# A change to a kernel

A Trainium2 kernel in Tile. Each change is traced through the code before it is run; then its result is given, and at the end why.

## The inputs

From the reference program:

~~~python
D_MODEL = 1024
BATCH = 1
SEQ = 1024
DEPTH = 1
NSA_HEADS = 8
NSA_KV_HEADS = 2
HEAD_DIM = 64
CMP_BLOCK = 32
CMP_STRIDE = 16
CMP_HIDDEN = 256
SEL_BLOCK = 64
N_SEL = 16
WINDOW = 512
Q_BLOCK = 64
FORCE_BONUS = 1e3
NEG_INF = -1e30
ROPE_THETA = 500000.0
ROPE_DIM = HEAD_DIM // 4
SSM_WIDTH = D_MODEL // 2
SSM_GROUP = 16
SSM_GROUPS = SSM_WIDTH // SSM_GROUP
SSM_STATE = 64
D_FF = 4 * D_MODEL
EPS = 1e-6
NSA_WIDTH = NSA_HEADS * HEAD_DIM
KV_WIDTH = NSA_KV_HEADS * HEAD_DIM
SPLITS = (NSA_WIDTH, 6 * KV_WIDTH, 3 * NSA_HEADS, SSM_WIDTH, 2 * D_MODEL)
IN_WIDTH = sum(SPLITS)
kernel_name = "hybrid_nsa_s5_gated_block"
~~~

The reference program's inputs, by name, type and shape:

~~~text
x: float32 [1, 1024, 1024]
norm_mix_g: float32 [1, 1024]
w_in: float32 [1, 1024, 3864]
cmp_pe: float32 [1, 32, 64]
cmp_k_w1: float32 [1, 2048, 256]
cmp_k_w2: float32 [1, 256, 64]
cmp_v_w1: float32 [1, 2048, 256]
cmp_v_w2: float32 [1, 256, 64]
ssm_lam_re: float32 [1, 32, 64]
ssm_lam_im: float32 [1, 32, 64]
ssm_log_step: float32 [1, 32]
ssm_b_re: float32 [1, 32, 64, 16]
ssm_b_im: float32 [1, 32, 64, 16]
ssm_c_re: float32 [1, 32, 16, 64]
ssm_c_im: float32 [1, 32, 16, 64]
ssm_d: float32 [1, 512]
w_attn_branch: float32 [1, 512, 1024]
w_ssm_val: float32 [1, 512, 1024]
w_ssm_gate: float32 [1, 512, 1024]
w_out: float32 [1, 1024, 1024]
norm_mlp_g: float32 [1, 1024]
w_up: float32 [1, 1024, 4096]
w_down: float32 [1, 4096, 1024]
norm_final_g: float32 [1024]
~~~

## The kernel

This version passes the check below.

~~~python
import math
from contextlib import ExitStack
import numpy as np
import concourse.bass as bass
import concourse.tile as tile
from concourse import mybir
from concourse.masks import make_identity
from concourse._compat import with_exitstack
F32 = mybir.dt.float32
F32R = mybir.dt.float32r
AF = mybir.ActivationFunctionType
ALU = mybir.AluOpType
AX = mybir.AxisListType
PSUM = bass.MemoryType.PSUM
DRAM = bass.MemoryType.DRAM
P = 128
S = 1024
D = 1024
NB = 8
KD = 8
NG = 32
QW = 524
NEG = -1e30
EPS = 1e-6
GELU_C = math.sqrt(2.0 / math.pi)
INV2PI = 1.0 / (2.0 * math.pi)
MAGIC = 12582912.0
PI2 = (6.28125, 1.9350051879882812e-3, 3.0199159819567529e-7)
PI_LO = 3.1415925
def f32(ap):
    return ap.bitcast(F32)
@with_exitstack
def hybrid_block(ctx: ExitStack, tc: tile.TileContext, a: dict, out: bass.AP, dbg=None):
    nc = tc.nc
    V, A, G, T = nc.vector, nc.scalar, nc.gpsimd, nc.tensor
    cpool = ctx.enter_context(tc.tile_pool(name="cpool", bufs=1))
    dram = ctx.enter_context(tc.tile_pool(name="scratch", bufs=1, space=DRAM))
    oppool = ctx.enter_context(tc.tile_pool(name="oppool", bufs=8))
    ident = cpool.tile([P, P], F32, name="ident")
    make_identity(nc, ident)
    identr = cpool.tile([P, P], F32R, name="identr")
    V.tensor_copy(identr, ident)
    g_mix = cpool.tile([P, KD], F32, name="g_mix")
    g_mlp = cpool.tile([P, KD], F32, name="g_mlp")
    neghalf = cpool.tile([P, 1], F32, name="neghalf")
    G.memset(neghalf, -0.5)
    def dtile(shape, name):
        return dram.tile(list(shape), F32, name=name)
    u_d = [dtile([P, 8, P], f"u_d{i}") for i in range(4)]
    y_d = [dtile([8, P, P], f"y_d{i}") for i in range(4)]
    kv_d = [dtile([P, 2, 512], f"kv_d{i}") for i in range(2)]
    qkv_d = [[dtile([P, QW], f"qkv_d{g}_{b}") for b in range(NB)] for g in range(2)]
    at_d = [dtile([P, S], f"at_d{i}") for i in range(4)]
    mg_d = [dtile([P, S], f"mg_d{i}") for i in range(16)]
    sb_d = [dtile([P, S], f"sb_d{i}") for i in range(8)]
    def operand(name):
        return oppool.tile([P, 2, S], F32R, name=name, tag="opT")
    def weights(pool, src, n, hi=None, lo=None):
        raw = pool.tile([P, n], F32, name="raw", tag="raw", bufs=nbuf[0])
        nc.sync.dma_start(raw, src)
        w = pool.tile([P, 2, n], F32R, name="w", tag="w", bufs=nbuf[1])
        (hi or A.copy)(w[:, 0, :], raw)
        (lo or V.tensor_tensor)(w[:, 1, :], raw, f32(w[:, 0, :]), op=ALU.subtract)
        return w
    def mm3(ps, pairs, first=True, last=True):
        n = len(pairs)
        for i, (wh, wl, xh, xl) in enumerate(pairs):
            T.matmul(ps, lhsT=wh, rhs=xh, start=first and i == 0, stop=False)
            T.matmul(ps, lhsT=wl, rhs=xh, start=False, stop=False)
            T.matmul(ps, lhsT=wh, rhs=xl, start=False, stop=last and i == n - 1)
    def rms_rows(pool, xb, jtag, jb):
        junk = pool.tile([P, D], F32, name="junk", tag=jtag, bufs=jb)
        ss = pool.tile([P, 2], F32, name="ss", tag="ss")
        A.activation(junk, xb, AF.Square, accum_out=ss[:, 0:1])
        V.tensor_scalar(ss[:, 1:2], ss[:, 0:1], 1.0 / D, EPS, op0=ALU.mult, op1=ALU.add)
        rstd = pool.tile([P, 1], F32, name="rstd", tag="rstd")
        G.tensor_tensor(rstd, ss[:, 1:2], neghalf, op=ALU.pow)
        return rstd
    def transpose_norm(pool, ppool, xs4, gain, dst, half):
        for k in range(KD):
            pt = ppool.tile([P, 512], F32, name="pt", tag="d")
            for j in range(4):
                T.transpose(pt[:, j * P:(j + 1) * P], xs4[j][:, k * P:(k + 1) * P], ident)
            sl = slice(half * 512, half * 512 + 512)
            A.activation(dst[k][:, 0, sl], pt, AF.Copy, scale=gain[:, k:k + 1])
            V.scalar_tensor_tensor(dst[k][:, 1, sl], pt, gain[:, k:k + 1], f32(dst[k][:, 0, sl]),
                                   op0=ALU.mult, op1=ALU.subtract)
    kvc = cpool.tile([P, 2, 2, 64], F32R, name="kvc")
    vcc = cpool.tile([64, 2, 2, 64], F32R, name="vcc")
    wp_ctx = ExitStack()
    wpool = wp_ctx.enter_context(tc.tile_pool(name="wpool", bufs=1))
    nbuf = [2, 4]
    hT = [operand(f"hT{k}") for k in range(KD)]
    with ExitStack() as st1:
        dps = st1.enter_context(tc.tile_pool(name="dps", bufs=3, space=PSUM))
        sps = st1.enter_context(tc.tile_pool(name="sps", bufs=5, space=PSUM))
        sp = st1.enter_context(tc.tile_pool(name="sp", bufs=1))
        tp = st1.enter_context(tc.tile_pool(name="tp", bufs=2))
        nc.sync.dma_start(g_mix, a["g_mix"])
        nc.sync.dma_start(g_mlp, a["g_mlp"])
        for half in range(2):
            xs4 = []
            for j in range(4):
                xb = tp.tile([P, D], F32, name="xb", tag="pb", bufs=10)
                nc.sync.dma_start(xb, a["x"][(half * 4 + j) * P:(half * 4 + j + 1) * P, :])
                rstd = rms_rows(tp, xb, "t4", 2)
                xs = tp.tile([P, D], F32, name="xs", tag="pb", bufs=10)
                V.tensor_scalar(xs, xb, rstd, None, op0=ALU.mult)
                xs4.append(xs)
            transpose_norm(tp, dps, xs4, g_mix, hT, half)
        def sc(name, n=NG):
            return sp.tile([P, n], F32, name=name)
        lre, lim, lst = sc("lre"), sc("lim"), sc("lst")
        nc.scalar.dma_start(lre, a["lam_re"])
        nc.scalar.dma_start(lim, a["lam_im"])
        nc.scalar.dma_start(lst, a["log_step"])
        bX, bY = (tp.tile([P, 512], F32, name=n, tag="pb", bufs=10) for n in ("bX", "bY"))
        cR, cI = (sc(n, 512) for n in ("cR", "cI"))
        nc.scalar.dma_start(bX, a["b_ri"])
        nc.scalar.dma_start(bY, a["b_ir"])
        nc.scalar.dma_start(cR, a["c_re"])
        nc.scalar.dma_start(cI, a["c_im"])
        dT = sp.tile([16, NG], F32, name="dT")
        nc.scalar.dma_start(dT, a["d_skip"])
        cidx = sp.tile([P, P], F32, name="cidx")
        G.iota(cidx, pattern=[[1, P]], base=0, channel_multiplier=0, allow_small_or_imprecise_dtypes=True)
        def tt(o, x, y, op):
            V.tensor_tensor(o, x, y, op=op)
        def reduce_angle(y, x, n):
            V.tensor_scalar(n, x, INV2PI, MAGIC, op0=ALU.mult, op1=ALU.add)
            V.tensor_scalar(n, n, -MAGIC, None, op0=ALU.add)
            V.scalar_tensor_tensor(y, n, -PI2[0], x, op0=ALU.mult, op1=ALU.add)
            V.scalar_tensor_tensor(y, n, -PI2[1], y, op0=ALU.mult, op1=ALU.add)
            V.scalar_tensor_tensor(y, n, -PI2[2], y, op0=ALU.mult, op1=ALU.add)
            V.tensor_scalar(y, y, PI_LO, -PI_LO, op0=ALU.min, op1=ALU.max)
        step, la, th, nn, sn, cs1, tmp, tmp2 = (sc(n) for n in ("step", "la", "th", "nn", "sn", "cs1", "tmp", "tmp2"))
        A.activation(step, lst, AF.Exp)
        tt(la, lre, step, ALU.mult)
        tt(th, lim, step, ALU.mult)
        reduce_angle(th, th, nn)
        A.activation(sn, th, AF.Sin)
        A.activation(tmp, th, AF.Sin, scale=0.5)
        tt(tmp, tmp, tmp, ALU.mult)
        V.tensor_scalar(cs1, tmp, -2.0, None, op0=ALU.mult)
        em = sc("em")
        V.tensor_scalar(tmp, la, 1.0 / 64.0, None, op0=ALU.mult)
        V.tensor_scalar(em, tmp, 1.0 / 720.0, 1.0 / 120.0, op0=ALU.mult, op1=ALU.add)
        for cf in (1.0 / 24.0, 1.0 / 6.0, 0.5, 1.0):
            tt(em, em, tmp, ALU.mult)
            V.tensor_scalar(em, em, cf, None, op0=ALU.add)
        tt(em, em, tmp, ALU.mult)
        for _ in range(6):
            V.scalar_tensor_tensor(em, em, 2.0, em, op0=ALU.add, op1=ALU.mult)
        er, rr, phi = sc("er"), sc("rr"), sc("phi")
        V.tensor_scalar(er, em, 1.0, None, op0=ALU.add)
        tt(rr, er, er, ALU.mult)
        tt(rr, rr, rr, ALU.mult)
        tt(rr, rr, rr, ALU.mult)
        V.tensor_scalar(phi, th, 8.0, None, op0=ALU.mult)
        reduce_angle(phi, phi, nn)
        pr = sp.tile([P, 9, NG], F32, name="pr")
        pi = sp.tile([P, 9, NG], F32, name="pi")
        G.memset(pr[:, 0, :], 1.0)
        G.memset(pi[:, 0, :], 0.0)
        qre, qim = sc("qre"), sc("qim")
        V.scalar_tensor_tensor(qre, cs1, 1.0, em, op0=ALU.add, op1=ALU.mult)
        tt(qre, qre, cs1, ALU.add)
        tt(qim, er, sn, ALU.mult)
        V.tensor_scalar(pr[:, 1, :], qre, 1.0, None, op0=ALU.add)
        V.tensor_copy(pi[:, 1, :], qim)
        for t in range(2, 9):
            tt(tmp, pr[:, t - 1, :], pr[:, 1, :], ALU.mult)
            tt(tmp2, pi[:, t - 1, :], pi[:, 1, :], ALU.mult)
            tt(pr[:, t, :], tmp, tmp2, ALU.subtract)
            tt(tmp, pr[:, t - 1, :], pi[:, 1, :], ALU.mult)
            tt(tmp2, pi[:, t - 1, :], pr[:, 1, :], ALU.mult)
            tt(pi[:, t, :], tmp, tmp2, ALU.add)
        den, fre, fim, frs, fis = (sc(n) for n in ("den", "fre", "fim", "frs", "fis"))
        tt(den, lre, lre, ALU.mult)
        tt(tmp, lim, lim, ALU.mult)
        tt(den, den, tmp, ALU.add)
        V.reciprocal(den, den)
        tt(fre, qre, lre, ALU.mult)
        tt(tmp, qim, lim, ALU.mult)
        tt(fre, fre, tmp, ALU.add)
        tt(fre, fre, den, ALU.mult)
        tt(fim, qim, lre, ALU.mult)
        tt(tmp, qre, lim, ALU.mult)
        tt(fim, fim, tmp, ALU.subtract)
        tt(fim, fim, den, ALU.mult)
        lo, hi = slice(0, 64), slice(64, 128)
        V.tensor_scalar(frs[lo], fre[lo], -1.0, None, op0=ALU.mult)
        V.tensor_copy(frs[hi], fre[hi])
        V.tensor_scalar(fis[lo], fim[lo], -1.0, None, op0=ALU.mult)
        V.tensor_copy(fis[hi], fim[hi])
        B1 = sp.tile([P, NG, 16], F32, name="B1")
        B2 = sp.tile([P, NG, 16], F32, name="B2")
        bt_ = tp.tile([P, NG, 16], F32, name="bt_", tag="t4")
        def bc(x):
            return x.unsqueeze(2).to_broadcast([P, NG, 16])
        bX3 = bX.rearrange("p (g c) -> p g c", c=16)
        bY3 = bY.rearrange("p (g c) -> p g c", c=16)
        tt(B1, bX3, bc(fre), ALU.mult)
        tt(bt_, bY3, bc(fis), ALU.mult)
        tt(B1, B1, bt_, ALU.add)
        tt(B2, bY3, bc(frs), ALU.mult)
        tt(bt_, bX3, bc(fim), ALU.mult)
        tt(B2, B2, bt_, ALU.subtract)
        a1 = sp.tile([P, 9, NG], F32, name="a1")
        a2 = sp.tile([P, 9, NG], F32, name="a2")
        V.tensor_copy(a1[lo], pr[lo])
        V.tensor_scalar(a1[hi], pi[hi], -1.0, None, op0=ALU.mult)
        V.tensor_scalar(a2[lo], pi[lo], -1.0, None, op0=ALU.mult)
        V.tensor_scalar(a2[hi], pr[hi], -1.0, None, op0=ALU.mult)
        rvr = sp.tile([P, 8, NG], F32, name="rvr")
        rvi = sp.tile([P, 8, NG], F32, name="rvi")
        for t in range(8):
            G.tensor_copy(rvr[:, 7 - t, :], pr[:, t, :])
            G.tensor_copy(rvi[:, 7 - t, :], pi[:, t, :])
        cR3 = cR.rearrange("p (g c) -> p g c", c=16)
        cI3 = cI.rearrange("p (g c) -> p g c", c=16)
        ddiag = sp.tile([16, NG, 16], F32, name="ddiag")
        V.tensor_tensor(ddiag, dT.unsqueeze(2).to_broadcast([16, NG, 16]),
                        ident[0:16, 0:16].unsqueeze(1).to_broadcast([16, NG, 16]), op=ALU.mult)
        def u_unit(i):
            w = weights(wpool, a["w_u"][i], S)
            ust = tp.tile([P, 8, P], F32, name="ust", tag="ust", bufs=1)
            for h in range(2):
                ps = dps.tile([P, 512], F32, name="ps_u", tag="d")
                mm3(ps, [(w[:, 0, k * P:(k + 1) * P], w[:, 1, k * P:(k + 1) * P],
                          hT[k][:, 0, h * 512:h * 512 + 512], hT[k][:, 1, h * 512:h * 512 + 512]) for k in range(KD)])
                A.copy(ust[:, :, h * 64:h * 64 + 64], ps.rearrange("p (c s) -> p s c", s=8))
            nc.sync.dma_start(u_d[i], ust)
        def kv_unit(i):
            w = weights(wpool, a["w_kvc"][i], S)
            kst = tp.tile([P, 2, 512], F32, name="kst", tag="ust", bufs=1)
            for h in range(2):
                ps = dps.tile([P, 512], F32, name="ps_k", tag="d")
                mm3(ps, [(w[:, 0, k * P:(k + 1) * P], w[:, 1, k * P:(k + 1) * P],
                          hT[k][:, 0, h * 512:h * 512 + 512], hT[k][:, 1, h * 512:h * 512 + 512]) for k in range(KD)])
                A.copy(kst[:, :, h * 256:h * 256 + 256], ps.rearrange("p (m r) -> p r m", r=2))
            nc.sync.dma_start(kv_d[i], kst)
        def qkv_group(g):
            ws = [weights(wpool, a["w_qkv"][g, j], 2 * QW) for j in range(4)]
            for b in range(NB):
                stg = tp.tile([P, QW], F32, name="stg", tag="stg")
                ps0 = dps.tile([P, 262], F32, name="ps_a", tag="d")
                ps1 = dps.tile([P, 262], F32, name="ps_b", tag="d")
                for k in range(KD):
                    w = ws[k // 2]
                    o = (k % 2) * QW
                    xh, xl = hT[k][:, 0, b * P:(b + 1) * P], hT[k][:, 1, b * P:(b + 1) * P]
                    f, l = k == 0, k == KD - 1
                    for c, ps in ((0, ps0), (262, ps1)):
                        wh, wl = w[:, 0, o + c:o + c + 262], w[:, 1, o + c:o + c + 262]
                        T.matmul(ps, lhsT=xh, rhs=wh, start=f, stop=False)
                        T.matmul(ps, lhsT=xh, rhs=wl, start=False, stop=False)
                        T.matmul(ps, lhsT=xl, rhs=wh, start=False, stop=l)
                A.copy(stg[:, 0:262], ps0)
                A.copy(stg[:, 262:524], ps1)
                nc.sync.dma_start(qkv_d[g][b], stg)
        def s5_prep(bt):
            gs = slice(bt * 8, bt * 8 + 8)
            x = tp.tile([P, 8, P], F32, name="ang", tag="t4")
            V.tensor_tensor(x, phi[:, gs].unsqueeze(2).to_broadcast([P, 8, P]),
                            cidx.unsqueeze(1).to_broadcast([P, 8, P]), op=ALU.mult)
            n = tp.tile([P, 8, P], F32, name="angn", tag="t4")
            reduce_angle(x, x, n)
            sinT = tp.tile([P, 8, P], F32, name="sinT", tag="pb", bufs=10)
            cosT = tp.tile([P, 8, P], F32, name="cosT", tag="pb", bufs=10)
            A.activation(sinT, x, AF.Sin)
            A.activation(n, x, AF.Sin, scale=0.5)
            V.tensor_tensor(n, n, n, op=ALU.mult)
            V.tensor_scalar(cosT, n, -2.0, 1.0, op0=ALU.mult, op1=ALU.add)
            def c4(c3):
                return c3[:, gs, :].unsqueeze(2).to_broadcast([P, 8, 9, 16])
            def p4(t3, n=9):
                return t3[:, :, gs].rearrange("p t g -> p g t").unsqueeze(3).to_broadcast([P, 8, n, 16])
            vv = tp.tile([P, 8, 9, 16], F32, name="vv", tag="vv", bufs=1)
            vt = tp.tile([P, 8, 9, 16], F32, name="vt", tag="t4")
            V.tensor_tensor(vv, c4(cR3), p4(a1), op=ALU.mult)
            V.tensor_tensor(vt, c4(cI3), p4(a2), op=ALU.mult)
            V.tensor_tensor(vv, vv, vt, op=ALU.add)
            vw = tp.tile([P, 8, 8, 16], F32, name="vw", tag="pb", bufs=10)
            A.copy(vw[0:64], vv[64:128, :, 1:9, :])
            A.activation(vw[64:128], vv[0:64, :, 1:9, :], AF.Copy, scale=-1.0)
            def r4(t3):
                return t3[:, :, gs].rearrange("p t g -> p g t").unsqueeze(2).to_broadcast([P, 8, 16, 8])
            wq = tp.tile([P, 8, 16, 8], F32, name="wq", tag="t4")
            wq2 = tp.tile([P, 8, 16, 8], F32, name="wq2", tag="t4")
            V.tensor_tensor(wq, B1[:, gs, :].unsqueeze(3).to_broadcast([P, 8, 16, 8]), r4(rvr), op=ALU.mult)
            V.tensor_tensor(wq2, B2[:, gs, :].unsqueeze(3).to_broadcast([P, 8, 16, 8]), r4(rvi), op=ALU.mult)
            V.tensor_tensor(wq, wq, wq2, op=ALU.add)
            w1 = tp.tile([P, 8, P], F32, name="w1s", tag="pb", bufs=10)
            w2 = tp.tile([P, 8, P], F32, name="w2s", tag="pb", bufs=10)
            for h in range(2):
                pw = sps.tile([P, 4, P], F32, name="pw", tag="s")
                for j in range(4):
                    T.transpose(pw[:, j, :], wq[:, h * 4 + j, :, :].rearrange("p c s -> p (c s)"), ident)
                hs = slice(h * 4, h * 4 + 4)
                A.copy(w1[:, hs, :], pw)
                A.copy(w2[:, hs, 0:64], pw[:, :, 64:128])
                A.activation(w2[:, hs, 64:128], pw[:, :, 0:64], AF.Copy, scale=-1.0)
            krow = tp.tile([16, 8, 8, 16], F32, name="krow", tag="pb", bufs=10)
            for h in range(2):
                pk = sps.tile([16, 4, P], F32, name="pk", tag="s")
                for j in range(4):
                    g = h * 4 + j
                    T.matmul(pk[:, j, :], lhsT=B1[:, bt * 8 + g, :],
                             rhs=vv[:, g, 0:8, :].rearrange("p t c -> p (t c)"), start=True, stop=True)
                A.copy(krow[:, h * 4:h * 4 + 4, :, :], pk.rearrange("p g (t c) -> p g t c", c=16))
            V.tensor_tensor(krow[:, :, 0, :], krow[:, :, 0, :], ddiag[:, gs, :], op=ALU.add)
            tz = tp.tile([P, 8, 8, 16], F32, name="tz", tag="pb", bufs=10)
            G.memset(tz, 0.0)
            tzv = tz.rearrange("(i s) g t c -> i s g t c", s=8)
            for s in range(8):
                nc.gpsimd.dma_start(tzv[:, s, :, s:8, :], krow[:, :, 0:8 - s, :])
            return sinT, cosT, vv, vw, w1, w2, tz
        def s5_main(bt, tabs):
            sinT, cosT, vv, vw, w1, w2, tz = tabs
            U = tp.tile([P, 8, P], F32, name="U", tag="pb", bufs=10)
            nc.sync.dma_start(U, u_d[bt].rearrange("(g i) s c -> (i s) g c", i=16))
            cG = tp.tile([P, 8, P + 1], F32, name="cG", tag="pb", bufs=10)
            sG = tp.tile([P, 8, P + 1], F32, name="sG", tag="pb", bufs=10)
            G.memset(cG[:, :, 0:1], 0.0)
            G.memset(sG[:, :, 0:1], 0.0)
            for h in range(2):
                hs = slice(h * 4, h * 4 + 4)
                p1 = sps.tile([P, 4, P], F32, name="p1", tag="s")
                p2 = sps.tile([P, 4, P], F32, name="p2", tag="s")
                for j in range(4):
                    g = h * 4 + j
                    T.matmul(p1[:, j, :], lhsT=w1[:, g, :], rhs=U[:, g, :], start=True, stop=True)
                    T.matmul(p2[:, j, :], lhsT=w2[:, g, :], rhs=U[:, g, :], start=True, stop=True)
                x1 = tp.tile([P, 4, P], F32, name="x1", tag="t2", bufs=3)
                x2 = tp.tile([P, 4, P], F32, name="x2", tag="t2", bufs=3)
                V.tensor_tensor(x1, p1, cosT[:, hs, :], op=ALU.mult)
                V.tensor_tensor(x2, p2, sinT[:, hs, :], op=ALU.mult)
                V.tensor_tensor(x1, x1, x2, op=ALU.add)
                gg = tp.tile([P, 4, P], F32, name="gg", tag="t2", bufs=3)
                for j in range(4):
                    g = bt * 8 + h * 4 + j
                    V.tensor_tensor_scan(gg[:, j, :], rr[:, g:g + 1].to_broadcast([P, P]), x1[:, j, :], 0.0,
                                         op0=ALU.mult, op1=ALU.add)
                V.tensor_tensor(cG[:, hs, 1:P + 1], gg, cosT[:, hs, :], op=ALU.mult)
                V.tensor_tensor(sG[:, hs, 1:P + 1], gg, sinT[:, hs, :], op=ALU.mult)
                py = sps.tile([P, 4, P], F32, name="py", tag="s")
                for j in range(4):
                    g = h * 4 + j
                    T.matmul(py[:, j, :], lhsT=tz[:, g, :, :].rearrange("p t c -> p (t c)"), rhs=U[:, g, :],
                             start=True, stop=False)
                    T.matmul(py[:, j, :], lhsT=vv[:, g, 1:9, :].rearrange("p t c -> p (t c)"), rhs=cG[:, g, 0:P],
                             start=False, stop=False)
                    T.matmul(py[:, j, :], lhsT=vw[:, g, :, :].rearrange("p t c -> p (t c)"), rhs=sG[:, g, 0:P],
                             start=False, stop=True)
                ysb = gelu(tp, py, [P, 4, P], "t2", 3)
                nc.sync.dma_start(y_d[bt][hs].rearrange("g p c -> p g c"), ysb)
        def gelu(pool, ps, shape, tag, bufs):
            y = pool.tile(shape, F32, name="gy", tag=tag, bufs=bufs)
            z = pool.tile(shape, F32, name="gz", tag=tag, bufs=bufs)
            A.copy(y, ps)
            V.tensor_tensor(z, y, y, op=ALU.mult)
            V.tensor_scalar(z, z, 0.044715, 1.0, op0=ALU.mult, op1=ALU.add)
            V.tensor_tensor(z, z, y, op=ALU.mult)
            A.activation(z, z, AF.Tanh, scale=GELU_C)
            V.scalar_tensor_tensor(z, z, 1.0, y, op0=ALU.add, op1=ALU.mult)
            V.tensor_scalar(z, z, 0.5, None, op0=ALU.mult)
            return z
        def compress(i):
            kc2 = tp.tile([P, 2, 512], F32, name="kc2", tag="t4")
            for r in range(2):
                nc.sync.dma_start(kc2[r * 64:(r + 1) * 64], kv_d[i][:, r, :].rearrange("(g d) m -> d g m", g=2))
            xj = tp.tile([P, 16, 2, 64], F32, name="xj", tag="xj", bufs=1)
            G.memset(xj[:, :, :, 63:64], 0.0)
            for g in range(2):
                for jh in range(2):
                    src = kc2[:, g, jh * 8:jh * 8 + 504].rearrange("p (n j) -> p j n", j=8)
                    V.tensor_tensor(xj[:, jh * 8:jh * 8 + 8, g, 0:63], src,
                                    pe2[:, jh * 8:jh * 8 + 8].unsqueeze(2).to_broadcast([P, 8, 63]), op=ALU.add)
            ph = sps.tile([P, 256], F32, name="ph", tag="s")
            for q in range(4):
                w1r = wpool.tile([P, S], F32, name="raw", tag="raw", bufs=nbuf[0])
                nc.sync.dma_start(w1r, a["w_c1"][i, q])
                for jj in range(4):
                    j = q * 4 + jj
                    T.matmul(ph, lhsT=xj[:, j, :, :].rearrange("p g n -> p (g n)"), rhs=w1r[:, jj * 256:jj * 256 + 256],
                             start=j == 0, stop=j == 15)
            hg = gelu(tp, ph, [P, 256], "t2", 3)
            pt = sps.tile([P, 2, P], F32, name="pth", tag="s")
            for c in range(2):
                T.transpose(pt[:, c, :], hg[:, c * P:(c + 1) * P], ident)
            hgT = tp.tile([P, 2, P], F32, name="hgT", tag="t2", bufs=3)
            V.tensor_copy(hgT, pt)
            for g in range(2):
                po = sps.tile([64, 64], F32, name="po", tag="s")
                for c in range(2):
                    T.matmul(po, lhsT=hgT[:, c, g * 64:g * 64 + 64], rhs=wc2[:, i, c, :], start=c == 0, stop=c == 1)
                if i == 1:
                    V.tensor_copy(vcc[:, g, 0, :], po)
                    V.tensor_tensor(vcc[:, g, 1, :], po, f32(vcc[:, g, 0, :]), op=ALU.subtract)
                else:
                    kk = tp.tile([64, 2, 2, 64], F32R, name="kkc", tag="kkc")
                    for dup in range(2):
                        V.tensor_copy(kk[:, 0, dup, :], po)
                    for dup in range(2):
                        V.tensor_tensor(kk[:, 1, dup, :], po, f32(kk[:, 0, dup, :]), op=ALU.subtract)
                    pk = sps.tile([P, 2, 64], F32R, name="pkc", tag="s")
                    for c in range(2):
                        T.transpose(pk[:, c, :], kk[:, c, :, :].rearrange("p e d -> p (e d)"), identr[0:64, 0:64])
                    V.tensor_copy(kvc[:, g, :, :], f32(pk))
        pe2 = sp.tile([P, 16], F32, name="pe2")
        nc.scalar.dma_start(pe2, a["pe2"])
        wc2 = sp.tile([P, 2, 2, 64], F32, name="wc2")
        nc.scalar.dma_start(wc2, a["w_c2"])
        for i in range(4):
            u_unit(i)
        tabs = s5_prep(0)
        for i in range(2):
            kv_unit(i)
        s5_main(0, tabs)
        tabs = s5_prep(1)
        for i in range(2):
            compress(i)
        qkv_group(0)
        s5_main(1, tabs)
        tabs = s5_prep(2)
        s5_main(2, tabs)
        tabs = s5_prep(3)
        qkv_group(1)
        s5_main(3, tabs)
    with ExitStack() as st2:
        ssp = st2.enter_context(tc.tile_pool(name="ssp", bufs=2, space=PSUM))
        tps = st2.enter_context(tc.tile_pool(name="tps", bufs=1, space=PSUM))
        ops = st2.enter_context(tc.tile_pool(name="ops", bufs=1, space=PSUM))
        dps = st2.enter_context(tc.tile_pool(name="dps2", bufs=2, space=PSUM))
        kp = st2.enter_context(tc.tile_pool(name="kp", bufs=6))
        ap_ = st2.enter_context(tc.tile_pool(name="ap_", bufs=1))
        mp = st2.enter_context(tc.tile_pool(name="mp", bufs=1))
        rope = mp.tile([P, NB, 2, 16], F32, name="rope")
        nc.scalar.dma_start(rope, a["rope"])
        cmask = mp.tile([P, S], F32, name="cmask")
        G.memset(cmask, 0.0)
        G.affine_select(out=cmask[:, S - P:S], in_=cmask[:, S - P:S], compare_op=ALU.is_ge, fill=NEG, base=0,
                        pattern=[[-1, P]], channel_multiplier=1)
        wmask = mp.tile([P, 5 * P], F32, name="wmask")
        G.memset(wmask, 0.0)
        G.affine_select(out=wmask[:, 4 * P:], in_=wmask[:, 4 * P:], compare_op=ALU.is_ge, fill=NEG, base=0,
                        pattern=[[-1, P]], channel_multiplier=1)
        G.affine_select(out=wmask[:, 0:P], in_=wmask[:, 0:P], compare_op=ALU.is_ge, fill=NEG, base=-1,
                        pattern=[[1, P]], channel_multiplier=-1)
        kmask = mp.tile([P, NB, 64], F32, name="kmask")
        G.memset(kmask, 0.0)
        G.affine_select(out=kmask, in_=kmask, compare_op=ALU.is_ge, fill=NEG, base=-31,
                        pattern=[[P, NB], [-16, 64]], channel_multiplier=1)
        anym = mp.tile([P, 1], F32, name="anym")
        G.memset(anym, 1.0)
        G.affine_select(out=anym, in_=anym, compare_op=ALU.is_ge, fill=0.0, base=-31,
                        pattern=[[0, 1]], channel_multiplier=1)
        kT = {}
        vT = {}
        def prep(g, b):
            raw = ap_.tile([P, QW], F32, name="qraw", tag="qraw", bufs=1)
            nc.scalar.dma_start(raw, qkv_d[g][b])
            q3 = raw[:, 0:256].rearrange("p (h d) -> p h d", d=64)
            r3 = raw[:, 0:384].rearrange("p (h d) -> p h d", d=64)
            qs = ap_.tile([P, 2, 4, 2, 64], F32R, name="qs", tag="qs", bufs=1)
            A.copy(qs[:, 0, :, 0, :], q3)
            V.tensor_tensor(qs[:, 0, :, 1, :], q3, f32(qs[:, 0, :, 0, :]), op=ALU.subtract)
            vt = kp.tile([P, 2, 2, 64], F32R, name="vt", tag="vt", bufs=10)
            v3 = raw[:, 384:512].rearrange("p (j d) -> p j d", d=64)
            A.copy(vt[:, :, 0, :], v3)
            V.tensor_tensor(vt[:, :, 1, :], v3, f32(vt[:, :, 0, :]), op=ALU.subtract)
            vT[g, b] = vt
            gt = ap_.tile([P, 4, 3], F32, name="gt", tag="gt", bufs=2)
            A.activation(gt, raw[:, 512:524].rearrange("p (h j) -> p h j", j=3), AF.Tanh, scale=0.5)
            V.tensor_scalar(gt, gt, 0.5, 0.5, op0=ALU.mult, op1=ALU.add)
            if b == 0:
                V.tensor_scalar(gt[:, :, 0], gt[:, :, 0], anym, None, op0=ALU.mult)
            tC = ap_.tile([P, 6, 16], F32, name="tC", tag="tC", bufs=1)
            tS = ap_.tile([P, 6, 16], F32, name="tS", tag="tS", bufs=1)
            V.tensor_tensor(tC, r3[:, :, 0:16], rope[:, b, 0, :].unsqueeze(1).to_broadcast([P, 6, 16]), op=ALU.mult)
            V.tensor_tensor(tS, r3[:, :, 0:16], rope[:, b, 1, :].unsqueeze(1).to_broadcast([P, 6, 16]), op=ALU.mult)
            V.tensor_tensor(r3[:, :, 0:8], tC[:, :, 0:8], tS[:, :, 8:16], op=ALU.subtract)
            V.tensor_tensor(r3[:, :, 8:16], tC[:, :, 8:16], tS[:, :, 0:8], op=ALU.add)
            A.copy(qs[:, 1, :, 0, :], q3)
            V.tensor_tensor(qs[:, 1, :, 1, :], q3, f32(qs[:, 1, :, 0, :]), op=ALU.subtract)
            kk = ap_.tile([P, 2, 2, 2, 64], F32R, name="kk", tag="kk", bufs=1)
            k3 = raw[:, 256:384].rearrange("p (j d) -> p j d", d=64)
            k4 = k3.unsqueeze(2).to_broadcast([P, 2, 2, 64])
            A.copy(kk[:, :, 0, :, :], k4)
            V.tensor_tensor(kk[:, :, 1, :, :], k4, f32(kk[:, :, 0, :, :]), op=ALU.subtract)
            qT = ap_.tile([P, 2, 4, P], F32R, name="qT", tag="qT", bufs=2)
            for r in range(2):
                pq = tps.tile([P, 4, P], F32R, name="pq", tag="t")
                for h in range(4):
                    T.transpose(pq[:, h, :], qs[:, r, h, :, :].rearrange("p e d -> p (e d)"), identr)
                A.copy(qT[:, r, :, :], f32(pq))
            pk = tps.tile([P, 4, P], F32R, name="pk", tag="t")
            for j in range(4):
                T.transpose(pk[:, j, :], kk[:, j // 2, j % 2, :, :].rearrange("p e d -> p (e d)"), identr)
            hf, o = b // 4, (b % 4) * P
            for j in range(2):
                if b % 4 == 0:
                    kT[g, j, hf] = kp.tile([P, 2, 512], F32R, name="kT", tag="kT", bufs=6)
                V.tensor_copy(kT[g, j, hf][:, :, o:o + P], f32(pk[:, 2 * j:2 * j + 2, :]))
            return qT, gt
        def pv(o_ps, pt_ps, vlist, first, last, rows=P):
            n = len(vlist)
            hi_ = ap_.tile([P, 2, 2, P], F32R, name="ph_", tag="ph_", bufs=2)
            lo_ = ap_.tile([P, 2, 2, P], F32R, name="pl_", tag="pl_", bufs=2)
            A.copy(hi_[0:rows, 0:n], pt_ps[0:rows, 0:n])
            V.tensor_tensor(lo_[0:rows, 0:n], pt_ps[0:rows, 0:n], f32(hi_[0:rows, 0:n]), op=ALU.subtract)
            for i, v in enumerate(vlist):
                T.matmul(o_ps, lhsT=v, rhs=hi_[0:rows, i], start=first and i == 0, stop=False)
                T.matmul(o_ps, lhsT=v, rhs=lo_[0:rows, i], start=False, stop=last and i == n - 1)
        def attention(g, b, qT, gt):
            pc_ps = tps.tile([P, 4, 64], F32, name="pc_ps", tag="t")
            for h in range(4):
                for e in range(2):
                    T.matmul(pc_ps[:, h, :], lhsT=qT[:, 0, h, :], rhs=kvc[:, g, e, :], start=e == 0, stop=e == 1)
            pc = ap_.tile([P, 4, 64], F32, name="pc", tag="pc", bufs=2)
            V.tensor_tensor(pc, pc_ps, kmask[:, b, :].unsqueeze(1).to_broadcast([P, 4, 64]), op=ALU.add)
            st = ap_.tile([P, 3, 4], F32, name="st", tag="st", bufs=2)
            V.tensor_reduce(st[:, 0, :], pc, axis=AX.X, op=ALU.max)
            V.tensor_tensor(pc, pc, st[:, 0, :].unsqueeze(2).to_broadcast([P, 4, 64]), op=ALU.subtract)
            A.activation(pc, pc, AF.Exp, scale=0.125)
            V.tensor_reduce(st[:, 1, :], pc, axis=AX.X, op=ALU.add)
            V.reciprocal(st[:, 2, :], st[:, 1, :])
            V.tensor_tensor(st[:, 2, :], st[:, 2, :], gt[:, :, 0], op=ALU.mult)
            V.tensor_tensor(pc, pc, st[:, 2, :].unsqueeze(2).to_broadcast([P, 4, 64]), op=ALU.mult)
            for hp in range(2):
                o_ps = ops.tile([P, 2, P], F32, name="o_ps", tag="o")
                pt = tps.tile([64, 1, 2, P], F32, name="ptc", tag="t")
                for j in range(2):
                    T.transpose(pt[:, 0, j, :], pc[:, hp * 2 + j, :], ident)
                pv(o_ps, pt, [vcc[:, g, :, :].rearrange("p e d -> p (e d)")], True, False, rows=64)
                for br in range(2):
                    k0 = max(0, b - 4) if br else 0
                    nk = b - k0 + 1
                    w = nk * P
                    st2_ = ap_.tile([P, 4, 2], F32, name="st2_", tag="st2_", bufs=4)
                    pp = []
                    for j in range(2):
                        h = hp * 2 + j
                        s_ps = ssp.tile([P, S], F32, name="s_ps", tag="s")
                        c = 0
                        while c < w:
                            kpos = k0 * P + c
                            hf, o = kpos // 512, kpos % 512
                            n = min(512 - o, w - c, 512 - c % 512)
                            for e in range(2):
                                T.matmul(s_ps[:, c:c + n], lhsT=qT[:, 1, h, :], rhs=kT[g, br, hf][:, e, o:o + n],
                                         start=e == 0, stop=e == 1)
                            c += n
                        msk = wmask if (br and b >= 4) else cmask[:, S - w:S]
                        V.tensor_tensor_reduce(s_ps[:, 0:w], s_ps[:, 0:w], msk, 1.0, NEG * 2, op0=ALU.add, op1=ALU.max,
                                               accum_out=st2_[:, 0, j:j + 1])
                        V.tensor_scalar(st2_[:, 1, j:j + 1], st2_[:, 0, j:j + 1], -0.125, None, op0=ALU.mult)
                        p = ap_.tile([P, S], F32, name="p", tag="p", bufs=4)
                        A.activation(p[:, 0:w], s_ps[:, 0:w], AF.Exp, scale=0.125, bias=st2_[:, 1, j:j + 1],
                                     accum_out=st2_[:, 2, j:j + 1])
                        V.reciprocal(st2_[:, 3, j:j + 1], st2_[:, 2, j:j + 1])
                        V.tensor_tensor(st2_[:, 3, j:j + 1], st2_[:, 3, j:j + 1], gt[:, h, 1 + br:2 + br], op=ALU.mult)
                        V.tensor_scalar(p[:, 0:w], p[:, 0:w], st2_[:, 3, j:j + 1], None, op0=ALU.mult)
                        pp.append(p)
                    for i0 in range(0, nk, 2):
                        n = min(2, nk - i0)
                        pt = tps.tile([P, 2, 2, P], F32, name="pt", tag="t")
                        for i in range(n):
                            for j in range(2):
                                T.transpose(pt[:, i, j, :], pp[j][:, (i0 + i) * P:(i0 + i + 1) * P], ident)
                        pv(o_ps, pt, [vT[g, k0 + i0 + i][:, br, :, :].rearrange("p e d -> p (e d)") for i in range(n)],
                           False, br == 1 and i0 + n == nk)
                ot = ap_.tile([64, 2, P], F32, name="ot", tag="ot", bufs=2)
                A.copy(ot, o_ps[64:128])
                os_ = ap_.tile([P, P], F32, name="os_", tag="os_", bufs=2)
                for j in range(2):
                    V.tensor_tensor(os_[j * 64:j * 64 + 64, :], o_ps[0:64, j, :], ot[:, j, :], op=ALU.add)
                nc.sync.dma_start(at_d[g * 2 + hp][:, b * P:(b + 1) * P], os_)
        def merge_unit(f):
            w = weights(wpool, a["w_mg"][f], S)
            st = ap_.tile([P, S], F32, name="mst", tag="mst", bufs=2)
            for h in range(2):
                ps = dps.tile([P, 512], F32, name="ps_m", tag="d")
                mm3(ps, [(w[:, 0, k * P:(k + 1) * P], w[:, 1, k * P:(k + 1) * P],
                          hT[k][:, 0, h * 512:h * 512 + 512], hT[k][:, 1, h * 512:h * 512 + 512]) for k in range(KD)])
                A.activation(st[:, h * 512:h * 512 + 512], ps, AF.Tanh, scale=0.5)
            nc.sync.dma_start(mg_d[f], st)
        def load_operand(src, name):
            raw = wpool.tile([P, S], F32, name="raw", tag="raw", bufs=nbuf[0])
            src(raw)
            o = operand(name)
            return raw, o
        def y_operand(bt):
            raw = wpool.tile([P, S], F32, name="raw", tag="raw", bufs=nbuf[0])
            rv = raw.rearrange("p (t c) -> p t c", t=8)
            for g in range(8):
                nc.sync.dma_start(rv[g * 16:(g + 1) * 16], y_d[bt][g].rearrange("(t i) c -> i t c", i=16))
            o = operand(f"yT{bt}")
            o4 = o.rearrange("p e (c t) -> p e t c", t=8)
            A.copy(o4[:, 0], rv)
            V.tensor_tensor(o4[:, 1], rv, f32(o4[:, 0]), op=ALU.subtract)
            return o
        def valgate(fp, yT):
            wv = weights(wpool, a["w_val"][fp], S)
            wg = weights(wpool, a["w_gate"][fp], S)
            for i in range(2):
                f = fp * 2 + i
                tb = ap_.tile([P, S], F32, name="tb", tag="mst", bufs=2)
                nc.scalar.dma_start(tb, mg_d[8 + f])
                for h in range(2):
                    hs = slice(h * 512, h * 512 + 512)
                    pss = []
                    for w in (wv, wg):
                        ps = dps.tile([P, 512], F32, name="ps_v", tag="d")
                        mm3(ps, [(w[:, 0, k * 256 + i * P:k * 256 + (i + 1) * P],
                                  w[:, 1, k * 256 + i * P:k * 256 + (i + 1) * P],
                                  yT[k][:, 0, hs], yT[k][:, 1, hs]) for k in range(4)])
                        pss.append(ps)
                    tg = ap_.tile([P, 512], F32, name="tg", tag="tg", bufs=1)
                    A.activation(tg, pss[1], AF.Tanh, scale=0.5)
                    V.scalar_tensor_tensor(tg, tg, 1.0, pss[0], op0=ALU.add, op1=ALU.mult)
                    V.scalar_tensor_tensor(tb[:, hs], tb[:, hs], 1.0, tg, op0=ALU.add, op1=ALU.mult)
                nc.sync.dma_start(sb_d[f], tb)
        seq = [(g, b) for g in range(2) for b in range(NB)]
        nxt = prep(*seq[0])
        for i, (g, b) in enumerate(seq):
            cur = nxt
            if i + 1 < len(seq):
                nxt = prep(*seq[i + 1])
            attention(g, b, *cur)
        for f in range(16):
            merge_unit(f)
        yT = [y_operand(i) for i in range(4)]
        for fp in range(4):
            valgate(fp, yT)
    wp_ctx.close()
    with ExitStack() as st3:
        dps = st3.enter_context(tc.tile_pool(name="dps3", bufs=8, space=PSUM))
        wpool = st3.enter_context(tc.tile_pool(name="wpool3", bufs=1))
        nbuf[:] = [3, 5]
        xp = st3.enter_context(tc.tile_pool(name="xp", bufs=1))
        with ExitStack() as st3a:
            ep = st3a.enter_context(tc.tile_pool(name="ep", bufs=1))
            aT = []
            for i in range(4):
                raw = wpool.tile([P, S], F32, name="raw", tag="raw", bufs=nbuf[0])
                nc.sync.dma_start(raw, at_d[i])
                o = operand(f"aT{i}")
                A.copy(o[:, 0], raw)
                V.tensor_tensor(o[:, 1], raw, f32(o[:, 0]), op=ALU.subtract)
                aT.append(o)
            mT = []
            for fp in range(4):
                w = weights(wpool, a["w_ab"][fp], S)
                for i in range(2):
                    f = fp * 2 + i
                    ta = ep.tile([P, S], F32, name="ta", tag="e4", bufs=5)
                    nc.scalar.dma_start(ta, mg_d[f])
                    sb = ep.tile([P, S], F32, name="sb", tag="e4", bufs=5)
                    nc.scalar.dma_start(sb, sb_d[f])
                    m = operand(f"mT{f}") if f < 4 else ep.tile([P, 2, S], F32R, name=f"mT{f}")
                    for h in range(2):
                        hs = slice(h * 512, h * 512 + 512)
                        ps = dps.tile([P, 512], F32, name="ps_ab", tag="d")
                        mm3(ps, [(w[:, 0, k * 256 + i * P:k * 256 + (i + 1) * P],
                                  w[:, 1, k * 256 + i * P:k * 256 + (i + 1) * P],
                                  aT[k][:, 0, hs], aT[k][:, 1, hs]) for k in range(4)])
                        V.scalar_tensor_tensor(ta[:, hs], ta[:, hs], 1.0, ps, op0=ALU.add, op1=ALU.mult)
                        V.scalar_tensor_tensor(ta[:, hs], sb[:, hs], 0.5, ta[:, hs], op0=ALU.mult, op1=ALU.add)
                        A.activation(m[:, 0, hs], ta[:, hs], AF.Copy, scale=0.5)
                        V.scalar_tensor_tensor(m[:, 1, hs], ta[:, hs], 0.5, f32(m[:, 0, hs]),
                                               op0=ALU.mult, op1=ALU.subtract)
                    mT.append(m)
            xr = []
            for b in range(NB):
                t = xp.tile([P, D], F32, name=f"xr{b}")
                nc.scalar.dma_start(t, a["x"][b * P:(b + 1) * P, :])
                xr.append(t)
            for c in range(2):
                ws = [weights(wpool, a["w_out"][c, j], S) for j in range(4)]
                for b in range(NB):
                    bs = slice(b * P, b * P + P)
                    ps = dps.tile([P, 512], F32, name="ps_o", tag="d")
                    mm3(ps, [(mT[k][:, 0, bs], mT[k][:, 1, bs],
                              ws[k // 2][:, 0, (k % 2) * 512:(k % 2) * 512 + 512],
                              ws[k // 2][:, 1, (k % 2) * 512:(k % 2) * 512 + 512]) for k in range(KD)])
                    V.tensor_tensor(xr[b][:, c * 512:c * 512 + 512], xr[b][:, c * 512:c * 512 + 512], ps, op=ALU.add)
            h2 = None
            h2T = None
            for half in range(2):
                xs4 = []
                for j in range(4):
                    b = half * 4 + j
                    rstd = rms_rows(ep, xr[b], "e4", 5)
                    xs = ep.tile([P, D], F32, name="xs", tag="e4", bufs=5)
                    V.tensor_scalar(xs, xr[b], rstd, None, op0=ALU.mult)
                    xs4.append(xs)
                if h2T is None:
                    h2T = [operand(f"h2T{k}") for k in range(KD)]
                transpose_norm(ep, dps, xs4, g_mlp, h2T, half)
        fpool = st3.enter_context(tc.tile_pool(name="fpool", bufs=1))
        gfin = fpool.tile([P, D], F32, name="gfin")
        nc.scalar.dma_start(gfin, a["g_fin"])
        def up(i):
            w = weights(wpool, a["w_up"][i], S)
            act = fpool.tile([P, 2, S], F32R, name="act", tag="act", bufs=4)
            for h in range(2):
                hs = slice(h * 512, h * 512 + 512)
                ps = dps.tile([P, 512], F32, name="ps_up", tag="d")
                mm3(ps, [(w[:, 0, k * P:(k + 1) * P], w[:, 1, k * P:(k + 1) * P],
                          h2T[k][:, 0, hs], h2T[k][:, 1, hs]) for k in range(KD)])
                r = fpool.tile([P, 512], F32, name="r", tag="r", bufs=2)
                A.activation(r, ps, AF.Relu)
                V.tensor_tensor(r, r, r, op=ALU.mult)
                A.copy(act[:, 0, hs], r)
                V.tensor_tensor(act[:, 1, hs], r, f32(act[:, 0, hs]), op=ALU.subtract)
            return act
        def down(i, acts, last):
            ws = [weights(wpool, a["w_down"][2 * i + j], S) for j in range(2)]
            for b in range(NB):
                bs = slice(b * P, b * P + P)
                for c in range(2):
                    cs = slice(c * 512, c * 512 + 512)
                    ps = dps.tile([P, 512], F32, name="ps_dn", tag="d")
                    mm3(ps, [(acts[j][:, 0, bs], acts[j][:, 1, bs], ws[j][:, 0, cs], ws[j][:, 1, cs]) for j in range(2)])
                    V.tensor_tensor(xr[b][:, cs], xr[b][:, cs], ps, op=ALU.add)
                if last:
                    rstd = rms_rows(fpool, xr[b], "junk", 1)
                    V.scalar_tensor_tensor(xr[b], xr[b], rstd, gfin, op0=ALU.mult, op1=ALU.mult)
                    nc.sync.dma_start(out[b * P:(b + 1) * P, :], xr[b])
        prev = None
        for i in range(16):
            cur = [up(2 * i), up(2 * i + 1)]
            if prev is not None:
                down(i - 1, prev, False)
            prev = cur
        down(15, prev, True)
def host_layout(inp):
    f = {k: np.asarray(v) for k, v in inp.items()}
    c = np.ascontiguousarray
    r = {"x": c(f["x"][0])}
    r["g_mix"] = c(f["norm_mix_g"][0].reshape(8, P).T)
    r["g_mlp"] = c(f["norm_mlp_g"][0].reshape(8, P).T)
    r["g_fin"] = c(np.broadcast_to(f["norm_final_g"][None, :], (P, D)))
    w = f["w_in"][0]
    kv0, gt0, u0, m0 = 512, 1280, 1304, 1816
    def ktile(m, n):
        kk, cc = m.shape
        return c(m.reshape(kk // P, P, cc // n, n).transpose(2, 1, 0, 3).reshape(cc // n, P, kk // P * n))
    wq = []
    for g in range(2):
        cols = [w[:, g * 256:g * 256 + 256]]
        for j in (2, 4, 3, 5):
            cols.append(w[:, kv0 + j * 128 + g * 64:kv0 + j * 128 + g * 64 + 64])
        cols.append(w[:, gt0 + g * 12:gt0 + g * 12 + 12])
        m = np.concatenate(cols, axis=1)
        wq.append(m.reshape(4, 2, P, QW).transpose(0, 2, 1, 3).reshape(4, P, 2 * QW))
    r["w_qkv"] = c(np.stack(wq))
    r["w_kvc"] = ktile(w[:, kv0:kv0 + 256], P)
    r["w_u"] = ktile(w[:, u0:u0 + 512], P)
    r["w_mg"] = ktile(w[:, m0:m0 + 2048], P)
    r["w_val"] = ktile(f["w_ssm_val"][0], 256)
    r["w_gate"] = ktile(f["w_ssm_gate"][0], 256)
    r["w_ab"] = ktile(f["w_attn_branch"][0], 256)
    r["w_out"] = c(f["w_out"][0].reshape(4, 2, P, 2, 512).transpose(3, 0, 2, 1, 4).reshape(2, 4, P, S))
    r["w_up"] = ktile(f["w_up"][0], P)
    r["w_down"] = c(f["w_down"][0].reshape(32, P, D))
    w1 = np.stack([f["cmp_k_w1"][0], f["cmp_v_w1"][0]])
    r["w_c1"] = c(w1.reshape(2, 4, 4, P, 256).transpose(0, 1, 3, 2, 4).reshape(2, 4, P, S))
    w2 = np.stack([f["cmp_k_w2"][0], f["cmp_v_w2"][0]])
    r["w_c2"] = c(w2.reshape(2, 2, P, 64).transpose(2, 0, 1, 3))
    r["pe2"] = c(f["cmp_pe"][0].reshape(16, 2, 64).transpose(1, 2, 0).reshape(P, 16))
    def dup(x, y):
        return c(np.concatenate([x, y], axis=0))
    for n, k in (("lam_re", "ssm_lam_re"), ("lam_im", "ssm_lam_im")):
        r[n] = dup(f[k][0].T, f[k][0].T)
    r["log_step"] = c(np.broadcast_to(f["ssm_log_step"][0][None, :], (P, NG)))
    br = f["ssm_b_re"][0].transpose(1, 0, 2).reshape(64, 512)
    bi = f["ssm_b_im"][0].transpose(1, 0, 2).reshape(64, 512)
    r["b_ri"], r["b_ir"] = dup(br, bi), dup(bi, br)
    cr = f["ssm_c_re"][0].transpose(2, 0, 1).reshape(64, 512)
    ci = f["ssm_c_im"][0].transpose(2, 0, 1).reshape(64, 512)
    r["c_re"], r["c_im"] = dup(cr, cr), dup(ci, ci)
    r["d_skip"] = c(f["ssm_d"][0].reshape(NG, 16).T)
    inv = np.float32(500000.0) ** (-(np.arange(8, dtype=np.float32) * np.float32(2.0)) / np.float32(16.0))
    ang = np.arange(S, dtype=np.float32)[:, None] * inv[None, :].astype(np.float32)
    cs = np.stack([np.tile(np.cos(ang), (1, 2)), np.tile(np.sin(ang), (1, 2))], axis=1).astype(np.float32)
    r["rope"] = c(cs.reshape(NB, P, 2, 16).transpose(1, 0, 2, 3))
    return r
def kernel(**inputs):
    import concourse.bacc as bacc
    from concourse.bass_utils import run_bass_kernel_spmd
    arrays = host_layout(inputs)
    nc = bacc.Bacc("TRN2", target_bir_lowering=False, num_devices=1)
    aps = {}
    for name, arr in arrays.items():
        aps[name] = nc.dram_tensor(name, arr.shape, mybir.dt.from_np(arr.dtype), kind="ExternalInput").ap()
    out = nc.dram_tensor("out_0_dram", (S, D), F32, kind="ExternalOutput").ap()
    with tile.TileContext(nc) as tc:
        hybrid_block(tc, aps, out)
    res = run_bass_kernel_spmd(nc, [arrays], core_ids=[0])
    return res.results[0]["out_0_dram"].reshape(1, S, D)
~~~

## The check

Each version is built for the chip and then run in the instruction-level simulator with its race detector on. The run must end, and the outputs must be finite and agree with the reference within bounds. A version can fail by a data race, a semaphore race, a deadlock, NaN or inf, wrong values, a read of memory that it has not written, or a refusal by the build. The simulator fills memory that was never written with NaN and refuses most reads of bytes that still belong to an earlier tile. Tile gives a tile its slot at its first write; tiles of one tag take their slots in the order in which the code first writes them, while other ready work may be reordered; a deadlock over slots is found when the kernel is built. The race detector takes semaphore waits and drains, with what follows from them, as order. Queue order serves between TensorE's matmuls and transposes, except in the row-tile case below; on another engine it does not order a compute instruction's write after an earlier compute instruction's read, whatever the distance. It also counts as data races, when nothing orders them, two engines on one PSUM bank and 32-partition quadrant, reads included; two matmuls from different row tiles of one tiling mode into one bank and quadrant; and two Pool instructions in which different Q7 cores both read or both write the same 16 partitions, the cores being counted from each operand's start partition. A wait on an engine's compute instruction covers its earlier compute instructions. Most reads of SBUF or PSUM bytes last written under another tensor's name are refused, padding included.

## Change 1, to the kernel above

~~~diff
--- before.py
+++ after.py
@@ -430,9 +430,9 @@
         s5_main(3, tabs)
     with ExitStack() as st2:
         ssp = st2.enter_context(tc.tile_pool(name="ssp", bufs=2, space=PSUM))
-        tps = st2.enter_context(tc.tile_pool(name="tps", bufs=1, space=PSUM))
+        tps = st2.enter_context(tc.tile_pool(name="tps", bufs=2, space=PSUM))
         ops = st2.enter_context(tc.tile_pool(name="ops", bufs=1, space=PSUM))
-        dps = st2.enter_context(tc.tile_pool(name="dps2", bufs=2, space=PSUM))
+        dps = st2.enter_context(tc.tile_pool(name="dps2", bufs=1, space=PSUM))
         kp = st2.enter_context(tc.tile_pool(name="kp", bufs=6))
         ap_ = st2.enter_context(tc.tile_pool(name="ap_", bufs=1))
         mp = st2.enter_context(tc.tile_pool(name="mp", bufs=1))
~~~

### Trace

1. The diff has one hunk with two altered lines, both PSUM pools of stage `st2`.
- `tps` (tag "t": `pq`, `pk`, `pc_ps`, `ptc`, `pt`) goes from `bufs=1` to `bufs=2`.
- `dps` named "dps2" (tag "d": `ps_m` in `merge_unit`, `ps_v` in `valgate`) goes from `bufs=2` to `bufs=1`.

2. Does PSUM still fit? The Trainium skill, page "PSUM — Partial Sum Buffer", gives 8 banks of 2 KiB per partition.
- `ssp`: `s_ps` is [P, 1024] fp32, 4096 B, 2 banks, times 2 slots = 4 banks.
- `tps`: `pq` and `pk` are [P, 4, 128] 4-byte, 2048 B. `pt` is [P, 2, 2, 128], 2048 B. `pc_ps` and `ptc` are 1024 B each. One slot is 1 bank, two slots are 2 banks.
- `ops`: `o_ps` is [P, 2, 128], 1024 B, padded to 1 bank.
- `dps2`: [P, 512] fp32, 2048 B, 1 bank, one slot.

Before: 8192 + 2048 + 2048 + 4096 = 16384 B. After: 8192 + 4096 + 2048 + 2048 = 16384 B. The total is still exactly 8 banks, so space is not refused.

3. Does a second "t" slot break anything? Every "t" tile is written by TensorE and read within its own function. `pq` is read by `A.copy(qT[:, r, :, :], f32(pq))` and `pk` by the copies into `kT`. `pc_ps` is read by the add of `kmask`. `ptc` and `pt` are read in `pv` as `pt_ps[0:rows, 0:n]`.

For b=0, nk=1, so n=1: `pt[:, 0, j, :]` is written and `0:1` is read. For b=2, br=0, nk=3: the trips have n=2 and then n=1, each reading only `0:n`. For b=7, br=0, nk=8: four trips of n=2. For `ptc`, 64 partitions are written and `rows=64` are read. No tile leans on a predecessor's bytes, so alternating slots exposes no unwritten read.

`pc_ps` matmuls use `start=e == 0` per head, and the groups run one after another, so stale written-bits in a new bank do not matter. The open `o_ps` group lives in its own pool and bank. The second slot only loosens waits.

4. `merge_unit` with one "d" slot. For f=0, h=0: `ps_m` takes the slot at the first matmul of `mm3` (`start=first and i == 0`), and 24 matmuls follow. Its only reader is `A.activation(st[:, h * 512:h * 512 + 512], ps, AF.Tanh, scale=0.5)`, after which it is released. For h=1 the next `ps_m` waits for that release. The activation needs `st` (tag "mst", 2 slots), whose earlier holder is freed by `nc.sync.dma_start(mg_d[f], st)`, which needs no later "d" tile. Trips f=8 and f=15 have the same shape. One tile is live at a time, so this part serializes and completes.

5. `valgate` with one "d" slot. Take fp=0, i=0, h=0, and `for w in (wv, wg):`.
- First trip: `ps = dps.tile([P, 512], F32, name="ps_v", tag="d")`, tile A, is written by 12 matmuls with `wv` and stored as `pss[0]`. It takes the single slot after the last `ps_m` is released.
- Second trip: tile B, same tag, is written by 12 matmuls with `wg` and stored as `pss[1]`. Its first write needs a slot, and A holds the only one.

6. When is A released? Its one reader is `V.scalar_tensor_tensor(tg, tg, 1.0, pss[0], op0=ALU.add, op1=ALU.mult)`. That instruction also reads `tg`. `tg` is written by `A.activation(tg, pss[1], AF.Tanh, scale=0.5)`, which reads B. So B's first matmul waits for A's release, A's release waits for the VectorE read, the VectorE read waits for the Tanh, and the Tanh waits for B's matmuls. The chain closes on itself.

7. Can reordering escape it? Tiles of one tag are first written in code order, so A precedes B. Even in the opposite order, B would be released after the Tanh and A could follow, but that order is not available for one tag. No line copies A out to SBUF before B is written. No `bufs=` override appears on the `ps_v` call, so the pool's value of 1 applies. With `bufs=2` A and B each held a bank, which is what the loop needs: two live tiles.

8. Remaining places. The name `dps` is rebound in `st1` ("dps", 3 slots) and `st3` ("dps3", 8 slots), and neither is touched. `valgate` and `merge_unit` run inside `st2` and see "dps2". No instruction, operand or semaphore is added or removed. The later trips of `valgate`, up to fp=3, i=1, h=1, have the same cycle but are never reached.

9. Weighing. Space stays at 16384 B, so a refusal for space does not come first. The wider `tps` is harmless and `merge_unit` only slows. The slot cycle between `pss[0]` and `pss[1]` in the first `valgate` trip holds on every schedule, and such a deadlock is found at build time, before any simulation. The forecast is a deadlock over the single "d" slot.

Verdict before the run: it deadlocks (chance of passing: 3 in 100).

### Result

The version deadlocked.

~~~text
DeadlockException: Deadlock detected!
Tile tb_8603 (needed by I-8604, InstDMACopy from kernel.py::610) is waiting for a slot of tag 'mst' of pool 'ap_' (bufs=2); all of that tag's slots are held by tb_8467, tb_8530.
Tile ps_v_8482 (needed by I-8483, InstMatmult from kernel.py::68) is waiting for a slot of tag 'd' of pool 'dps2' (bufs=1); all of that tag's slots are held by ps_v_8469.
Tile w_8731 (needed by I-8732, InstTensorCopy from kernel.py::62) is waiting for a slot of tag 'w' (without tag= or offset=, a tile's tag is its name) of pool 'wpool' (bufs=4); all of that tag's slots are held by w_8459, w_8464, w_8595, w_8600.
Tile raw_8865 (needed by I-8866, InstDMACopy from kernel.py::60) is waiting for a slot of tag 'raw' (without tag= or offset=, a tile's tag is its name) of pool 'wpool' (bufs=2); all of that tag's slots are held by raw_8729, raw_8734.
If the tiles on a line above must be live at the same time, raise bufs= for their tag or give some of them another tag.
  line 800, in kernel: with tile.TileContext(nc) as tc:
~~~

## Trying a fix

Steps 5 and 6 found it: `ps_v_8482` waits for the one slot of tag 'd' in `dps2`, held by `ps_v_8469`. The tb, w and raw waits follow from it. Gating first frees that slot after the Tanh and keeps both pool changes within PSUM.

~~~diff
--- before.py
+++ after.py
@@ -611,14 +611,13 @@
                 for h in range(2):
                     hs = slice(h * 512, h * 512 + 512)
-                    pss = []
-                    for w in (wv, wg):
+                    tg = ap_.tile([P, 512], F32, name="tg", tag="tg", bufs=1)
+                    for w in (wg, wv):
                         ps = dps.tile([P, 512], F32, name="ps_v", tag="d")
                         mm3(ps, [(w[:, 0, k * 256 + i * P:k * 256 + (i + 1) * P],
                                   w[:, 1, k * 256 + i * P:k * 256 + (i + 1) * P],
                                   yT[k][:, 0, hs], yT[k][:, 1, hs]) for k in range(4)])
-                        pss.append(ps)
-                    tg = ap_.tile([P, 512], F32, name="tg", tag="tg", bufs=1)
-                    A.activation(tg, pss[1], AF.Tanh, scale=0.5)
-                    V.scalar_tensor_tensor(tg, tg, 1.0, pss[0], op0=ALU.add, op1=ALU.mult)
+                        if w is wg:
+                            A.activation(tg, ps, AF.Tanh, scale=0.5)
+                    V.scalar_tensor_tensor(tg, tg, 1.0, ps, op0=ALU.add, op1=ALU.mult)
                     V.scalar_tensor_tensor(tb[:, hs], tb[:, hs], 1.0, tg, op0=ALU.add, op1=ALU.mult)
                 nc.sync.dma_start(sb_d[f], tb)
~~~

The gate tile's only reader is now the Tanh, which needs no later "d" tile, so the value tile can take the slot. After the loop `ps` is the value tile, and the product is unchanged. PSUM stays at 16384 B. The single `tg` slot is freed by the second `V.scalar_tensor_tensor`, before the next Tanh. A second fault behind the deadlock remains possible, but both weights are still loaded in the same order, and steps 3 and 4 hold. Chance of passing: 94 in 100.

The patched version passed the check.

The run confirms that the build orders the slots and that the values agree in the simulator; the patched version was not run on a chip. The patch cures the fault and keeps both pool changes. The value matmuls can no longer run before the Tanh. `merge_unit`, the other user of tag "d", has one live tile at a time and needs no mending.

## Why change 1 failed

The rule is the message's own: tiles that must be live at the same time need as many slots of their tag. `valgate` wrote both `ps_v` tiles before the first had its only read, and that read depended on the second. Before the change, `bufs=2` of `dps2` protected these lines by giving each tile a bank.

On a chip. The build stops while the instructions are being ordered, so no program exists and nothing reaches a chip.

The trace in hindsight. The forecast was right. Steps 5 and 6 decided it, and step 7 closed the way out. The PSUM total of step 2 recounts to 8192 + 4096 + 2048 + 2048 = 16384 B, and the matmul counts of 24 per half in `merge_unit` and 12 per tile in `valgate` hold. The patched version keeps `tps` at 2 slots and `dps2` at 1. In the simulator that bears out step 3 on the second "t" slot and step 4 on `merge_unit`. The words "within its own function" in step 3 do not fit `ptc` and `pt`, which `attention` writes and `pv` reads, as the same step says; its conclusion does not rest on them. The order that step 7 called unavailable, gate tile first, became available once the patch wrote it into the code.

To carry over. When a change lowers `bufs` of a pool, count for each use of its tags how many tiles are written before the first of them has its last read. If that last read depends on a later tile of the same tag, as that of `pss[0]` does on `pss[1]`, the slots must cover all the tiles that are live together, or one of them must take another tag that has room, or the code must finish reading the first before it writes the second.
